# A change to a kernel

A Trainium2 kernel in Tile. Each change is traced through the code before it is run; then its result is given, and at the end why.

## The inputs

From the reference program:

~~~python
D_MODEL = 2048
BATCH = 1
SEQ = 512
DEPTH = 1
DEC_BATCH = 8
DEC_SEQ = 4
PAST_LEN = 2048
PAGE_SIZE = 128
HEAD_DIM = 128
N_MIX_HEADS = D_MODEL // HEAD_DIM
GMLP_GROUPS = N_MIX_HEADS // 4
GMLP_GW = HEAD_DIM
GMLP_W = GMLP_GROUPS * GMLP_GW
DIL_WINDOWS = (128, 512, 2048)
DIL_RATES = (1, 4, 16)
N_DIL = len(DIL_WINDOWS)
H_PER = (N_MIX_HEADS - GMLP_GROUPS) // N_DIL
N_ATTN_HEADS = N_DIL * H_PER
ATTN_W = N_ATTN_HEADS * HEAD_DIM
D_IN = 3 * ATTN_W + 2 * GMLP_W
D_OUT_MIX = H_PER * HEAD_DIM + GMLP_W
CHUNK = 128
QBLK = 128
D_FF = 4 * D_MODEL
NUM_BUCKETS = 32
MAX_EXACT = NUM_BUCKETS // 2
REL_MAX_DIST = 2048
EPS = 1e-6
kernel_name = "hymba_gmlp_dilated_window_decoder_step"
_drawn_inputs = setup_inputs
def setup_inputs(seed: int = 0) -> dict:
    key = jax.random.key(seed)
    ks = jax.random.split(key, 20)
    f32 = jnp.float32
    def nrm(k, shape, scale):
        return jax.random.normal(k, shape, f32) * scale
    def gain(k, shape):
        return 1.0 + nrm(k, shape, 0.02)
    return {
        "x_prompt": nrm(ks[0], (BATCH, SEQ, D_MODEL), 1.0),
        "x_sample": nrm(ks[1], (DEC_BATCH, DEC_SEQ, D_MODEL), 1.0),
        "cache_kv_w128": nrm(ks[2], (DEPTH, DEC_BATCH, 2, min(DIL_WINDOWS[0], PAST_LEN), H_PER, HEAD_DIM), 1.0),
        "cache_kv_w512": nrm(ks[3], (DEPTH, DEC_BATCH, 2, min(DIL_WINDOWS[1], PAST_LEN), H_PER, HEAD_DIM), 1.0),
        "cache_kv_w2048": nrm(ks[4], (DEPTH, DEC_BATCH, 2, min(DIL_WINDOWS[2], PAST_LEN), H_PER, HEAD_DIM), 1.0),
        "norm_mix": gain(ks[5], (DEPTH, D_MODEL)),
        "w_in": nrm(ks[6], (DEPTH, D_MODEL, D_IN), D_MODEL ** -0.5),
        "q_norm": gain(ks[7], (DEPTH, HEAD_DIM)),
        "k_norm": gain(ks[8], (DEPTH, HEAD_DIM)),
        "rel_bias": nrm(ks[9], (NUM_BUCKETS, N_ATTN_HEADS), 0.5),
        "gmlp_v_norm": gain(ks[10], (DEPTH, GMLP_W)),
        "gmlp_w": nrm(ks[11], (DEPTH, GMLP_GROUPS, CHUNK, CHUNK), CHUNK ** -0.5),
        "gmlp_b": gain(ks[12], (DEPTH, GMLP_GROUPS, CHUNK)),
        "w_out": nrm(ks[13], (DEPTH, D_OUT_MIX, D_MODEL), D_OUT_MIX ** -0.5),
        "norm_ffn": gain(ks[14], (DEPTH, D_MODEL)),
        "w_up": nrm(ks[15], (DEPTH, D_MODEL, D_FF), D_MODEL ** -0.5),
        "w_down": nrm(ks[16], (DEPTH, D_FF, D_MODEL), D_FF ** -0.5),
    }
def setup_inputs(seed=0):
    import zlib
    import numpy as np
    out = dict(_drawn_inputs(seed))
    spreads = {}
    factors = {'norm_mix': 2.683,
     'q_norm': 8.0,
     'k_norm': 3.807,
     'gmlp_v_norm': 2.7,
     'gmlp_b': 5.112,
     'norm_ffn': 3.269}
    for name, (base, spread) in spreads.items():
        noise = np.random.default_rng([zlib.crc32(name.encode()), seed]).standard_normal(out[name].shape)
        drawn = base * np.exp(spread * noise) if base else spread * noise
        out[name] = __import__('jax').numpy.asarray(drawn.astype(out[name].dtype))
    for name, factor in factors.items():
        out[name] = (out[name] * factor).astype(out[name].dtype)
    return out
~~~

## The kernel

This version passes the check below. Parts that the changes do not touch are left out, as marked.

~~~python
from contextlib import ExitStack
from functools import partial
from itertools import islice
import numpy as np
import concourse.bass as bass
import concourse.tile as tile
from concourse import mybir
from concourse._compat import with_exitstack
F32 = mybir.dt.float32
F32R = mybir.dt.float32r
BF16 = mybir.dt.bfloat16
AF = mybir.ActivationFunctionType
OP = mybir.AluOpType
AX = mybir.AxisListType
P = 128
D = 2048
KD = D // P
NP_ = 512
NS = 32
N = NP_ + NS
NH = N // 2
LA = 92
WA = NH + LA
LB = NH - LA
NW = 2 * WA + 2 * LB
NHEAD = 4
NG = 3
DFF = 4 * D
CHM = 8
NCH = DFF // (CHM * P)
EPS = 1e-6
AHEAD = 3
SCALE = P ** -0.5
NEG = -1e30
OUT_ORDER = [0, 1, 2, 4, 5, 6, 7, 3]
def halves(t):
    return t.rearrange("p (a b) -> p a b", a=2)
def block_cols(t, c):
    return t[:, :NP_].rearrange("p (r i) -> p r i", r=4)[:, :, 32 * c:32 * c + 32]
@with_exitstack
def hybrid_layer_kernel(ctx, tc, xT, w_in, w_out, w_up, w_down, kc1, kc23, vc1, vc23, gains, biasp,
                        biass, gw, gws, gb, consts, y, kout, vout, gvout):
    nc = tc.nc
    V, A, G, S = nc.vector, nc.scalar, nc.gpsimd, nc.sync
    mm, tr = nc.tensor.matmul, nc.tensor.transpose
    ctx.enter_context(tc.manual_schedule())
    cp = ctx.enter_context(tc.tile_pool(name="cp", bufs=1))
    wp = ctx.enter_context(tc.tile_pool(name="wp", bufs=2))
    big = ctx.enter_context(tc.tile_pool(name="big", bufs=1))
    dp = ctx.enter_context(tc.tile_pool(name="dp", bufs=1, space=bass.MemoryType.DRAM))
    ps = ctx.enter_context(tc.tile_pool(name="ps", bufs=1, space=bass.MemoryType.PSUM))
    srcs = [w_in[i] for i in range(w_in.shape[0])] + [w_out[i] for i in range(w_out.shape[0])]
    for c in range(NCH):
        srcs += [w_up[16 * c + i] for i in range(2 * CHM)] + [w_down[KD * c + i] for i in range(KD)]
    stream = Stream(srcs[4:])
    def load(src):
        raw = wp.tile([P, 8, P], F32, name="raw", bufs=3)
        S.dma_start(out=raw, in_=src)
        return raw
    def split_half(raw, j, copy=A.copy):
        wh = wp.tile([P, 4, P], F32R, name="wh", bufs=AHEAD + 1)
        wl = wp.tile([P, 4, P], F32R, name="wl", bufs=AHEAD + 1)
        r = raw[:, 4 * j:4 * j + 4, :]
        copy(wh, r)
        V.tensor_tensor(wl, r, wh.bitcast(F32), op=OP.subtract)
        return wh, wl
    def mm3(pt, w, j, act, start, stop):
        wh, wl = w
        ah, al = act
        for n, (wt, at) in enumerate(((wh, ah), (wh, al), (wl, ah))):
            for c in range(2):
                mm(pt[:, c, :NH], wt[:, j, :], at[:, c * NH:(c + 1) * NH],
                   start=start and n == 0, stop=stop and n == 2)
    def mm3_wide(pt, lc, w, j, act, start, stop):
        wh, wl = w
        mm(lc[:, :2 * LB], wh[:, j, :], act[:, 2 * WA:], start=start, stop=stop)
        for c in range(2):
            mm(pt[:, c, :WA], wh[:, j, :], act[:, c * WA:(c + 1) * WA], start=start, stop=False)
        for c in range(2):
            mm(pt[:, c, :NH], wl[:, j, :], act[:, c * WA:c * WA + NH], start=False, stop=stop)
    def product_wide(acts):
        pt, lc = main_psum(), small_psum()
        n = len(acts)
        for k in range(0, n, 4):
            if k == 4 and later:
                later.pop(0)()
            w = stream.get(load, split_half)
            for j in range(4):
                mm3_wide(pt, lc, w, j, acts[k + j], k + j == 0, k + j == n - 1)
        return pt, lc
    def low_parts(pt, lc):
        return ((slice(0, LA), pt[:, :, NH:WA]), (slice(LA, NH), halves(lc[:, :2 * LB])))
    def split_wide(act, src):
        hi = halves(act[:, :2 * WA])
        A.copy(hi[:, :, :NH], halves(src))
        for cols, dst in ((slice(0, LA), hi[:, :, NH:WA]), (slice(LA, NH), halves(act[:, 2 * WA:]))):
            V.tensor_tensor(dst, halves(src)[:, :, cols], hi[:, :, cols].bitcast(F32), op=OP.subtract)
    def product(pt, acts, between=None):
        n = len(acts)
        for k in range(0, n, 4):
            if k == 4 and later:
                later.pop(0)()
            if between is not None:
                between(k // 4)
            w = stream.get(load, split_half)
            for j in range(4):
                mm3(pt, w, j, acts[k + j], k + j == 0, k + j == n - 1)
    def main_psum():
        return ps.tile([P, 2, 512], F32, name="pt", bufs=2)
    def view(pt):
        return pt[:, :, :NH]
    def small_psum():
        return ps.tile([P, 512], F32, name="sm", bufs=2)
    def split(h, l, src):
        A.activation(h, src, AF.Copy)
        V.tensor_tensor(l, src, h.bitcast(F32), op=OP.subtract)
    cs = cp.tile([P, 160], F32, name="cs")
    gn = cp.tile([P, 38], F32, name="gn")
    ident, sel = cs[:, 0:128], cs[:, 128:160]
    ones = cp.tile([P, 32], F32, name="ones")
    rb = cp.tile([P, N], F32, name="rb")
    def sum_rows(ssq):
        pm = small_psum()
        for c in range(2):
            mm(pm[32 * c:32 * c + 32, :NH], ones, ssq[:, c * NH:(c + 1) * NH], start=True, stop=True)
        return pm
    def inv_rows(pool, pm, n, name, e2=None):
        vr = pool.tile([64, NH], F32, name="vr")
        V.tensor_scalar(vr, pm[:64, :NH], 1.0 / n, EPS, op0=OP.mult, op1=OP.add)
        if e2 is not None:
            V.tensor_scalar(e2, vr, EPS, None, op0=OP.mult)
        return rsqrt_rows(pool, vr, name)
    def rsqrt_rows(pool, v, name):
        y0, t = (pool.tile([64, NH], F32, name="rs", tag="tb", bufs=2) for _ in range(2))
        A.activation(t, v, AF.Sqrt)
        V.reciprocal(y0, t)
        V.scalar_tensor_tensor(t, y0, -0.5, v, op0=OP.mult, op1=OP.mult)
        V.tensor_tensor(t, t, y0, op=OP.mult)
        V.scalar_tensor_tensor(v, t, 1.5, y0, op0=OP.add, op1=OP.mult)
        rows = dp.tile([64, NH], F32, name=name)
        G.dma_start(out=rows, in_=v)
        return rows[:]
    def spread(dst, rows, j=0):
        G.dma_start(out=halves(dst), in_=bass.AP(tensor=rows.tensor, offset=rows.offset + j * NH,
                                                 ap=[[0, P], [32 * NH, 2], [1, NH]]))
    hh = [big.tile([P, N], F32R, name=f"hh{k}", tag=f"a{k}") for k in range(KD)]
    att = ExitStack()
    ap = att.enter_context(tc.tile_pool(name="ap", bufs=1))
    hl = [ap.tile([P, N], F32R, name=f"hl{k}") for k in range(KD)]
    e2 = ap.tile([64, NH], F32, name="e2")
    ej = ap.tile([P, 63], F32, name="ej")
    zt = [ap.tile([P, N], F32, name=f"z{j}", tag=f"z{j}") for j in range(6)]
    plan, later = Plan(1.9), []
    def vtile():
        return ap.tile([P, N], F32, name="v", bufs=2)
    S.dma_start(out=gn, in_=gains)
    V.memset(ones, 1.0)
    A.activation(rb[:, :32], ones, AF.Square)
    xs = [x for k in range(8) for x in (lambda t: (t[:, :N], t[:, N:]))(
        big.tile([P, NW], F32, name=f"x{k}", tag=f"c{k}"))]
    ssq = ap.tile([P, N], F32, name="ssq", tag="ss")
    pts = [main_psum() for _ in range(2)]
    raws = {}
    def first_load(m, c):
        if (m, c // 2) not in raws:
            raws[m, c // 2] = wp.tile([P, 8, P], F32, name="raw", bufs=3)
        j = slice(4 * (c % 2), 4 * (c % 2) + 4)
        S.dma_start(out=raws[m, c // 2][:, j, :], in_=w_in[2 * m + c // 2][:, j, :])
    def first_act(k):
        A.activation(hh[k], xs[k], AF.Copy, scale=gn[:, k:k + 1])
        V.scalar_tensor_tensor(hl[k], xs[k], gn[:, k:k + 1], hh[k].bitcast(F32), op0=OP.mult, op1=OP.subtract)
    def square(k):
        if k == 0:
            A.activation(ssq, xs[k], AF.Square)
        else:
            sq = ap.tile([P, N], F32, name="xq", tag="fb", bufs=3)
            A.activation(sq, xs[k], AF.Square)
            G.tensor_tensor(ssq, ssq, sq, op=OP.add)
    def x_mean():
        rows = inv_rows(ap, sum_rows(ssq), D, "xr", e2)
        spread(rb, rows)
    def first_mm(m, k, w):
        mm3(pts[m], w, k % 4, (hh[k], hl[k]), k == 0, k == KD - 1)
    for c in range(4):
        S.dma_start(out=xs[4 * c], in_=xT[4 * c])
        first_load(0, c)
        w0 = split_half(raws[0, c // 2], c % 2, copy=V.tensor_copy)
        first_act(4 * c)
        first_load(1, c)
        w1 = split_half(raws[1, c // 2], c % 2, copy=V.tensor_copy)
        for k in range(4 * c + 1, 4 * c + 4):
            S.dma_start(out=xs[k], in_=xT[k])
            first_act(k)
        if c < 3:
            for k in range(4 * c, 4 * c + 4):
                first_mm(0, k, w0)
                first_mm(1, k, w1)
    for m, w in enumerate((w0, w1)):
        for k in range(KD - 4, KD):
            first_mm(m, k, w)
    stream.fill(load, split_half, 3)
    cat = [big.tile([P, NW], F32R, name=f"cat{k}", tag=f"c{k}") for k in range(8)]
    cath, catl = [t[:, :N] for t in cat], [t[:, N:] for t in cat]
    G.dma_start(out=cs, in_=consts[:, :160])
    G.memset(ej, 0.0)
    G.memset(ej[:, 31:32], 1.0 / P)
    for k in range(KD):
        plan.at(k // 2, partial(square, k))
    plan.at(11, x_mean, 3.5)
    def in_tile(i):
        if i < 2:
            return pts[i]
        pt = main_psum()
        product(pt, list(zip(hh, hl)), lambda c: plan.step())
        return pt
    def quad(dst, src):
        for a in range(4):
            for b in range(4):
                G.tensor_copy(dst[32 * a:32 * a + 32, b:b + 1], src[32 * b:32 * b + 32, a:a + 1])
    def to_blocks(src):
        t = ap.tile([P, NP_], F32, name="tb", bufs=2)
        A.copy(t.rearrange("p (c r i) -> p r c i", c=4, r=4), src[:, :NP_].rearrange("p (r c i) -> p r c i", r=4, c=4))
        return t
    class Head:
        def __init__(self, h):
            self.h, self.vn, self.q4 = h, [], {}
            self.k, self.q = zt[0::2], zt[1::2]
        def start(self):
            at = plan.at
            at(0, self.norm, 3.5)
            at(3, partial(self.scale, 0), 1.6)
            at(6, partial(self.scale, 1), 1.6)
            at(6, self.scores_block)
            at(7, self.bias_block, 1.3)
            at(8, partial(self.scale, 2), 1.6)
            at(8, partial(self.scores_stride, 1))
            at(10, partial(self.scores_stride, 2))
            at(9, partial(self.bias_stride, 1), 0.65)
            at(11, partial(self.bias_stride, 2), 0.65)
            for g, n in enumerate((7, 9, 11)):
                at(n, partial(self.query, g))
            at(11, self.sample_new, 0.2)
# ... lines 243 to 254 left out
        def norm(self):
            vr = ap.tile([64, NH], F32, name="vr")
            V.tensor_tensor(vr, self.ms[:64, :NH], e2, op=OP.add)
            self.rows = rsqrt_rows(ap, vr, f"fr{self.h}")
            self.fb = [self.factor(j) for j in range(3)]
            self.bp = ap.tile([P, 4, P], F32, name="bp")
            G.dma_start(out=self.bp, in_=biasp[self.h])
            self.bs = ap.tile([NS, 480], F32, name="bs")
            G.dma_start(out=self.bs, in_=biass[self.h])
            self.ss = ap.tile([P, 15, P], F32, name="ss")
            self.sq = ps.tile([P, 512], F32, name="ms")
        def factor(self, j):
            fb = ap.tile([P, N], F32, name="fb", bufs=3)
            spread(fb, self.rows, j)
            return fb
        def scale(self, g):
            for j in (2 * g, 2 * g + 1):
                c = 36 + j % 2
                V.scalar_tensor_tensor(zt[j], zt[j], gn[:, c:c + 1], self.fb[j], op0=OP.mult, op1=OP.mult)
            if g < 2:
                self.fb += [self.factor(j) for j in ((3, 4), (5,))[g]]
            if g == 0:
                self.q0 = to_blocks(self.q[0])
            q4 = self.q4[g] = ap.tile([P, NS, 4], F32, name="q4", bufs=2)
            V.tensor_copy(q4, self.q[g][:, NP_:, None].to_broadcast([P, NS, 4]))
            G.dma_start(out=kout[g * NHEAD + self.h], in_=self.k[g])
        def sample_scores(self, g):
            mm(self.sq[:, 96 + g * P:96 + (g + 1) * P], self.q4[g].rearrange("p a b -> p (a b)"), ident,
               start=True, stop=True)
            mm(self.sq[:NS, g * NS:(g + 1) * NS], self.q[g][:, NP_:], self.k[g][:, NP_:], start=True, stop=True)
        def scores_block(self):
            self.sp = {}
            for lo in range(2):
                sp = self.sp[3 + lo] = small_psum()
                for b in range(lo, 4):
                    mm(sp[:, (b - lo) * P:(b - lo + 1) * P], self.q0[:, b * P:(b + 1) * P],
                       block_cols(self.k[0], b - lo), start=True, stop=True)
            self.sample_scores(0)
        def scores_stride(self, g):
            sp = self.sp[g] = small_psum()
            for r in range(4):
                c = slice(r * P, (r + 1) * P)
                mm(sp[:, c], self.q[g][:, c], self.k[g][:, c], start=True, stop=True)
            self.sample_scores(g)
        def bias(self, key, o, n, t):
            V.scalar_tensor_tensor(self.ss[:, o:o + n, :], self.sp[key][:, :n * P].rearrange("p (r c) -> p r c", r=n),
                                   SCALE, self.bp[:, t, None, :].to_broadcast([P, n, P]), op0=OP.mult, op1=OP.add)
        def bias_block(self):
            self.bias(3, 8, 4, 2)
            self.bias(4, 12, 3, 3)
        def bias_stride(self, g):
            self.bias(g, 4 * (g - 1), 4, g - 1)
        def query(self, g):
            if g == 0:
                self.qs = ap.tile([P, NG, P], F32, name="qs")
            A.copy(self.qs[:, g, :], self.sq[:, 96 + g * P:96 + (g + 1) * P])
        def sample_new(self):
            self.s32 = ap.tile([NS, 480], F32, name="s32")
            V.scalar_tensor_tensor(self.s32[:, 384:], self.sq[:NS, :96], SCALE, self.bs[:, 384:],
                                   op0=OP.mult, op1=OP.add)
        def maxima(self):
            mx = self.mx = ap.tile([P, 15], F32, name="mx")
            self.st = ap.tile([P, 6, 4], F32, name="st")
            V.tensor_reduce(mx[:, 8:15], self.ss[:, 8:15, :], axis=AX.X, op=OP.max)
            V.tensor_tensor(mx[:, 9:12], mx[:, 9:12], mx[:, 12:15], op=OP.max)
            quad(self.st[:, 0, :], mx[:, 8:12])
            V.tensor_reduce(mx[:, 0:8], self.ss[:, 0:8, :], axis=AX.X, op=OP.max)
        def maxima2(self):
            mb, mx = self.st[:, 0, :], self.mx
            V.tensor_tensor(mb, mb, mx[:, 0:4], op=OP.max)
            V.tensor_tensor(mb, mb, mx[:, 4:8], op=OP.max)
            V.tensor_scalar(mb, mb, -1.0, None, op0=OP.mult)
            quad(self.st[:, 1, :], mb)
            self.dn = ap.tile([P, 15], F32, name="dn")
        def stat(self, i, t):
            n = t % 4 if t < 12 else t - 11
            return self.st[:, i + (t >= 8), n:n + 1]
        def exps(self, lo, hi):
            for t in range(lo, hi):
                A.activation(self.ss[:, t, :], self.ss[:, t, :], AF.Exp, bias=self.stat(0, t), scale=1.0,
                             accum_out=self.dn[:, t:t + 1])
        def sums(self):
            da, dn = self.st[:, 3, :], self.dn
            V.tensor_copy(da[:, 0:1], dn[:, 8:9])
            V.tensor_tensor(da[:, 1:4], dn[:, 9:12], dn[:, 12:15], op=OP.add)
            quad(self.st[:, 2, :], da)
        def sums2(self):
            db, dn = self.st[:, 2, :], self.dn
            V.tensor_tensor(db, db, dn[:, 0:4], op=OP.add)
            V.tensor_tensor(db, db, dn[:, 4:8], op=OP.add)
            V.reciprocal(self.st[:, 4, :], db)
            quad(self.st[:, 5, :], self.st[:, 4, :])
        def weigh(self, n):
            for t in range(4 * n, min(4 * n + 4, 15)):
                A.activation(self.ss[:, t, :], self.ss[:, t, :], AF.Copy, scale=self.stat(4, t))
        def turn(self, n):
            c = 4 if n < 3 else 3
            tp = small_psum()
            for i in range(c):
                tr(tp[:, i * P:(i + 1) * P], self.ss[:, 4 * n + i, :], ident)
            pt = self.pt = ap.tile([P, 4, P], F32, name="ptr", bufs=2)
            A.copy(pt[:, :c, :], tp[:, :c * P].rearrange("p (r c) -> p r c", r=c))
            self.pts = getattr(self, "pts", []) + [pt]
        def values(self, n):
            if n == 0:
                self.po = ps.tile([P, 512], F32, name="po")
            for i in range(4 if n < 3 else 3):
                if n < 2:
                    mm(self.po[:, i * P:(i + 1) * P], self.vn[1 + n][:, i, :], self.pts[n][:, i, :],
                       start=n == 0 and i == 0, stop=False)
                else:
                    mm(block_cols(self.po, i + n - 2), self.vn[0][:, i, :], self.pts[n][:, i, :],
                       start=False, stop=n == 3 and i == 2)
        def store(self):
            c, l = cath[self.h], catl[self.h]
            A.activation(c[:, :NP_], self.po, AF.Copy)
            V.tensor_tensor(l[:, :NP_], self.po, c[:, :NP_].bitcast(F32), op=OP.subtract)
        def value_tile(self, g, t):
            if g == 0:
                self.vs = ap.tile([NS, NG, P], F32, name="vs", bufs=2)
# ... lines 375 to 378 left out
            vn = ap.tile([P, 4, P], F32, name=f"vn{g}")
# ... lines 380 to 384 left out
        def caches(self):
            out = []
            for i in range(16 * NG + 3):
                if i < 16 * NG:
                    g, c = divmod(i % (8 * NG), 8)
                    c1, c23 = (kc1, kc23) if i < 8 * NG else (vc1, vc23)
                    kt = ap.tile([P, 4, P], F32, name="kv", bufs=4)
# ... lines 392 to 402 left out
        def sample(self):
            sc = ap.tile([P, NG, 32], F32, name="sc")
            tiles = self.caches()
            for g, k0, kt in islice(tiles, 8 * NG):
                for i in range(4):
                    jk = ap.tile([P, P], BF16, name="jk", bufs=4)
# ... lines 409 to 415 left out
            sm = ap.tile([NS, 3], F32, name="sst")
# ... lines 417 to 422 left out
            pr = ap.tile([P, NG, 32], F32, name="pr")
            G.dma_start(out=pr.rearrange("p g k -> p (g k)"), in_=s32[:, :384])
            yield 2
            pn = ap.tile([NS, NG, NS], F32, name="pn")
            accs = [ap.tile([P, P], F32, name=f"ac{i}") for i in range(4)]
# ... lines 428 to 450 left out
            V.tensor_tensor(l[:, NP_:], tp[:, :NS], c[:, NP_:].bitcast(F32), op=OP.subtract)
    def norm_sum(head, j, sq):
        for c in range(2):
            mm(head.ms[32 * c:32 * c + 32, :NH], ej[:, 31 - j:63 - j], sq[:, c * NH:(c + 1) * NH],
               start=j == 0, stop=j == 5)
        if j == 5:
            plan.at(1, head.start)
    i = 0
    for h in range(NHEAD):
        head = Head(h)
        head.ms = ps.tile([P, 512], F32, name="ms")
# ... lines 462 to 476 left out
    gwt = ap.tile([P, 4, P], F32, name="gwt", tag="bp")
    gwst = ap.tile([NS, 4, NS], F32, name="gwst")
    trm = ap.tile([P, 160], F32, name="trm")
    gts = ap.tile([NS, 4, P], F32, name="gts")
    gsm = ap.tile([P, 4, NS], F32, name="gsm")
    def gate_start():
        rows = inv_rows(ap, sum_rows(ssq), 4 * P, "gr")
        fg = ap.tile([P, N], F32, name="fg", tag="fb", bufs=3)
        spread(fg, rows)
        G.dma_start(out=trm, in_=consts[:, 160:])
        G.dma_start(out=gwt, in_=gw)
        G.dma_start(out=gwst, in_=gws)
# ... lines 489 to 497 left out
    def gate_u(f, u):
        A.activation(u, u, AF.Gelu)
        gates[f]["u"] = u
    def gate_scale(f, fg):
        g = zt[f]
        V.scalar_tensor_tensor(g, g, gn[:, 32 + f:33 + f], fg, op0=OP.mult, op1=OP.mult)
        G.dma_start(out=gvout[f], in_=g[:, NP_:])
        if f == 0:
            tril, trils = trm[:, :P], trm[:NS, P:]
            V.tensor_tensor(gwt, gwt, tril[:, None, :].to_broadcast([P, 4, P]), op=OP.mult)
            V.tensor_tensor(gwst, gwst, trils[:, None, :].to_broadcast([NS, 4, NS]), op=OP.mult)
    def gate_block(f):
        gates[f]["blocks"] = to_blocks(zt[f])
    def gate_load(f):
        gbt = gates[f]["b"] = ap.tile([P, N], F32, name="gbt", tag="fb", bufs=3)
        G.dma_start(out=gbt, in_=gb[f:f + 1].partition_broadcast(P))
    def gate_turn(f):
        gt = gates[f]["t"] = ap.tile([P, 4, P], F32, name="gt", tag="ptr", bufs=2)
        tp = small_psum()
        for c in range(4):
            tr(tp[:, c * P:(c + 1) * P], gates[f]["blocks"][:, c * P:(c + 1) * P], ident)
        A.copy(gt, tp.rearrange("p (r c) -> p r c", r=4))
    def gate_sample_turn():
        tp = small_psum()
        for f in range(4):
            tr(tp[:NS, f * P:(f + 1) * P], zt[f][:, NP_:], ident)
        A.copy(gts, tp[:NS, :].rearrange("p (f d) -> p f d", f=4))
    def gate_sample_mix():
        tp = ps.tile([P, 512], F32, name="ms")
        for f in range(4):
            mm(tp[:, f * NS:(f + 1) * NS], gts[:, f, :], gwst[:, f, :], start=True, stop=True)
        A.copy(gsm, tp[:, :4 * NS].rearrange("p (f t) -> p f t", f=4))
    def gate_mix(f):
        po = gates[f]["po"] = ps.tile([P, 512], F32, name=("po", "ms")[f % 2])
        for c in range(4):
            mm(block_cols(po, c), gates[f]["t"][:, c, :], gwt[:, f, :], start=True, stop=True)
    def gate_add(f):
        g, gbt = zt[f], gates[f]["b"]
        V.tensor_tensor(g[:, :NP_], gates[f]["po"], gbt[:, :NP_], op=OP.add)
        V.tensor_tensor(g[:, NP_:], gsm[:, f, :], gbt[:, NP_:], op=OP.add)
        plan.at(1, partial(gate_done, f), 0.6)
    def gate_done(f):
        if "u" not in gates[f]:
            plan.at(1, partial(gate_done, f), 0.6)
            return
        g = zt[f]
        V.tensor_tensor(g, g, gates[f]["u"], op=OP.mult)
        split(cath[4 + f], catl[4 + f], g)
    def gate_gelu(f, g):
        A.activation(g, g, AF.Gelu)
        if f == 0:
            A.activation(ssq, g, AF.Square)
        else:
            sq = vtile()
            A.activation(sq, g, AF.Square)
            plan.at(1, partial(V.tensor_tensor, ssq, ssq, sq, op=OP.add))
    ssq = vtile()
    for f in range(4):
        pt = in_tile(i)
        i += 1
        g = zt[f]
        V.tensor_tensor(halves(g), view(pt), halves(rb), op=OP.mult)
        plan.at(1, partial(gate_gelu, f, g))
    plan.at(3, gate_start, 3.0)
    for f in range(4):
        pt = in_tile(i)
        i += 1
        u = vtile() if f == 2 else zt[4 + f % 2]
        V.tensor_tensor(halves(u), view(pt), halves(rb), op=OP.mult)
        plan.at(1, partial(gate_u, f, u))
    x1 = [big.tile([P, N], F32, name=f"x1{k}", tag=f"a{k}") for k in range(KD)]
    for m in range(KD):
        G.dma_start(out=x1[m], in_=xT[m])
    out_acts = [(cath[k], catl[k]) for k in OUT_ORDER]
    pts = [main_psum() for _ in range(2)]
    for part in range(2):
        if part:
            plan.drain()
        for pt in pts:
            if not part:
                plan.step()
            w = stream.get(load, split_half)
            for j in range(4):
                k = 4 * part + j
                mm3(pt, w, j, out_acts[k], k == 0, k == 7)
    att.close()
    ph = ctx.enter_context(tc.tile_pool(name="ph", bufs=1))
    xg = [ph.tile([P, NW], F32R, name=f"xg{k}") for k in range(KD)]
    ssq = ph.tile([P, N], F32, name="ssq2")
    for m in range(KD):
        if m < 2:
            pt = pts[m]
        else:
            pt = main_psum()
            product(pt, out_acts)
        V.tensor_tensor(halves(x1[m]), view(pt), halves(x1[m]), op=OP.add)
        t = ph.tile([P, N], F32, name="r", bufs=2)
        A.activation(t, x1[m], AF.Copy, scale=gn[:, 16 + m:17 + m])
        split_wide(xg[m], t)
        if m == 0:
            A.activation(ssq, x1[m], AF.Square)
        else:
            sq = ph.tile([P, N], F32, name="sq2", bufs=2)
            A.activation(sq, x1[m], AF.Square)
            V.tensor_tensor(ssq, ssq, sq, op=OP.add)
    later.append(lambda: spread(rb, inv_rows(ph, sum_rows(ssq), D, "x1r")))
    acts = [big.tile([P, NW], F32R, name=f"act{k}", tag=f"c{k}") for k in range(CHM)]
    for c in range(NCH):
        for f in range(CHM):
            pt, lc = product_wide(xg)
            r = ph.tile([P, N], F32, name="r", bufs=2)
            for cols, part in low_parts(pt, lc):
                A.copy(halves(r)[:, :, cols], part)
            V.tensor_tensor(halves(r), view(pt), halves(r), op=OP.add)
            V.scalar_tensor_tensor(r, r, 0.0, rb, op0=OP.max, op1=OP.mult)
            A.activation(r, r, AF.Square)
            split_wide(acts[f], r)
        for m in range(KD):
            pt, lc = product_wide(acts)
            for cols, part in low_parts(pt, lc):
                o = halves(x1[m])[:, :, cols]
                V.tensor_tensor(o, part, o, op=OP.add)
            V.tensor_tensor(halves(x1[m]), view(pt), halves(x1[m]), op=OP.add)
            if c == NCH - 1:
                G.dma_start(out=y[m], in_=x1[m])
class Stream:
    def __init__(self, srcs):
        self.srcs, self.raws, self.ready, self.done = srcs, [], [], 0
    def get(self, load, split):
        self.fill(load, split, AHEAD + 1)
        return self.ready.pop(0)
    def fill(self, load, split, ahead):
        n = len(self.srcs)
        while len(self.ready) < ahead and self.done < 2 * n:
            u = self.done // 2
            while len(self.raws) < min(u + 3, n):
                self.raws.append(load(self.srcs[len(self.raws)]))
            self.ready.append(split(self.raws[u], self.done % 2))
            self.done += 1
class Plan:
    def __init__(self, budget):
        self.now, self.budget, self.left, self.events, self.lanes = 0, budget, 0.0, [], []
    def at(self, slots, fn, cost=0.0):
        self.events.append((self.now + slots, fn, cost))
    def lane(self, slots, gen):
        self.lanes.append([self.now + slots, gen])
    def step(self):
        left = min(self.left, 0) + self.budget
        due = [e for e in self.events if e[0] <= self.now]
        self.events = [e for e in self.events if e[0] > self.now]
        for _, fn, cost in due:
            fn()
            left -= cost
        for lane in self.lanes:
            while lane[1] is not None and lane[0] <= self.now and left > 0:
                got = next(lane[1], None)
                if got is None:
                    lane[1] = None
                elif isinstance(got, int):
                    lane[0] = self.now + got
                else:
                    left -= got
        self.lanes = [lane for lane in self.lanes if lane[1] is not None]
        self.left = left
        self.now += 1
    def drain(self):
        while self.events or self.lanes:
            self.step()
def _constants():
    i = np.arange(P)
    tok = 4 * (i % 32) + i // 32
    c = np.zeros((P, 320), np.float32)
    c[:, 0:128] = np.eye(P)
    c[:, 128:160] = i[:, None] // 4 == np.arange(NS)[None, :]
    c[:, 160:288] = tok[:, None] <= tok[None, :]
    s = np.arange(NS)
    c[:NS, 288:320] = (s[:, None] % 8 == s[None, :] % 8) & (s[:, None] // 8 <= s[None, :] // 8)
    return c
def _bucket(dist):
    dist = np.asarray(dist)
    d = np.maximum(dist, 1).astype(np.float32)
    large = 16 + (np.log(d / 16) / np.log(2048 / 16) * 16).astype(np.int32)
    return np.where(dist < 16, dist, np.minimum(large, 31))
def _bias_tables(rel_bias):
    rel = np.concatenate([rel_bias, np.full((1, 12), NEG, np.float32)], axis=0)
    def take(dist, valid, g):
        idx = np.where(valid, _bucket(np.where(valid, dist, 0)), 32)
        return rel[idx][..., 4 * g:4 * g + 4]
    i = np.arange(P)
    sub = i[:, None] - i[None, :]
# ... lines 688 to 698 left out
    cache = [take(P + t[:, None] - j[None, :], j[None, :] >= t[:, None], 0),
             take(np.broadcast_to(4 * (P - j), (NS, P)), np.ones((NS, P), bool), 1),
             take(np.broadcast_to(16 * (P - j), (NS, P)), np.ones((NS, P), bool), 2)]
    cache = np.stack(cache, 0).reshape(3, NS, 4, 32, 4).transpose(4, 1, 2, 0, 3).reshape(4, NS, 384)
    same = b[:, None] == b[None, :]
    dt = t[:, None] - t[None, :]
    new = [take(dt, same & (dt >= 0), 0), take(dt, same & (dt == 0), 1), take(dt, same & (dt == 0), 2)]
    new = np.stack(new, 0).transpose(3, 1, 0, 2).reshape(4, NS, 96)
    return np.ascontiguousarray(biasp.transpose(2, 0, 1, 3)), np.concatenate([cache, new], axis=2)
def _units(w, kt, order=None):
    k, m = w.shape
    u = w.reshape(k // (kt * P), kt, P, m // P, P).transpose(3, 0, 2, 1, 4)
    if order is not None:
        u = u[order]
    return np.ascontiguousarray(u)
def _layout(x):
    xp = x["x_prompt"][0].reshape(P, 4, D).transpose(1, 0, 2).reshape(NP_, D)
    xa = np.concatenate([xp, x["x_sample"].transpose(1, 0, 2).reshape(NS, D)], axis=0)
    out = {"x": np.ascontiguousarray(xa.T).reshape(KD, P, N)}
    order = []
    for h in range(NHEAD):
        for g in range(NG):
            order += [12 + 4 * g + h, 4 * g + h]
        order += [24 + 4 * g + h for g in range(NG)]
    order += [40 + f for f in range(4)] + [36 + f for f in range(4)]
    out["w_in"] = _units(x["w_in"][0], 8, order).reshape(88, P, 8, P)
    wo = _units(x["w_out"][0], 8).reshape(16, P, 8, P)[:, :, OUT_ORDER]
    wo[:2] = wo[:2].reshape(2, P, 2, 4, P).transpose(2, 1, 0, 3, 4).reshape(2, P, 8, P)
    out["w_out"] = np.ascontiguousarray(wo)
    out["w_up"] = _units(x["w_up"][0], 8).reshape(128, P, 8, P)
    wd = _units(x["w_down"][0], 8)
    out["w_down"] = np.ascontiguousarray(wd.transpose(1, 0, 2, 3, 4)).reshape(NCH * KD, P, 8, P)
    c1 = x["cache_kv_w128"][0].reshape(8, 2, 4, 4, 8, 4, P)
    c4 = x["cache_kv_w512"][0].reshape(8, 2, 4, 4, 8, 4, 4, P)
    c16 = x["cache_kv_w2048"][0].reshape(8, 2, 4, 4, 8, 16, 4, P)[:, :, :, :, :, :4]
    for n, name in enumerate("kv"):
        out[name + "c1"] = np.ascontiguousarray(c1[:, n].transpose(4, 2, 0, 1, 3, 5))
        both = np.stack([c4[:, n], c16[:, n]], 0)
        out[name + "c23"] = np.ascontiguousarray(both.transpose(6, 0, 3, 5, 1, 2, 4, 7)).reshape(4, 2, 4, P, 8, P)
    out["gains"] = np.concatenate([
        x["norm_mix"][0].reshape(KD, P).T, x["norm_ffn"][0].reshape(KD, P).T,
        x["gmlp_v_norm"][0].reshape(4, P).T, x["k_norm"][0][:, None], x["q_norm"][0][:, None]], axis=1)
    out["biasp"], out["biass"] = _bias_tables(x["rel_bias"])
    i = np.arange(P)
    tok = 4 * (i % 32) + i // 32
    gw = x["gmlp_w"][0]
    out["gw"] = np.ascontiguousarray(gw[:, tok][:, :, tok].transpose(2, 0, 1))
    gws = np.zeros((NS, 4, NS), np.float32)
    for b in range(8):
# ... lines 748 to 750 left out
    pos = np.where(col < NP_, (4 * (col % P) + col // P) % P, (col - NP_) // 8)
    out["gb"] = np.ascontiguousarray(x["gmlp_b"][0][:, pos])
    out["consts"] = _constants()
    return out
_OUTS = {"y": (KD, P, N), "kout": (12, P, N), "vout": (12, P, N), "gvout": (4, P, NS)}
def kernel(**inputs):
    import concourse.bacc as _bacc
    from concourse.bass_utils import run_bass_kernel_spmd as _run
    nc = _bacc.Bacc("TRN2", target_bir_lowering=False, num_devices=1)
    arrays, args = {}, []
    for name, a in _layout({k: np.asarray(v) for k, v in inputs.items()}).items():
        a = np.ascontiguousarray(a)
        arrays[f"in_{name}_dram"] = a
        args.append((name, nc.dram_tensor(f"in_{name}_dram", a.shape, mybir.dt.from_np(a.dtype),
                                          kind="ExternalInput").ap()))
    for name, shape in _OUTS.items():
        args.append((name, nc.dram_tensor(f"out_{name}_dram", shape, F32, kind="ExternalOutput").ap()))
    args = dict(args)
    with tile.TileContext(nc) as tc:
        hybrid_layer_kernel(tc, args.pop("x"), **args)
    r = _run(nc, [arrays], core_ids=[0]).results[0]
    y, ko, vo, gv = (r[f"out_{n}_dram"] for n in _OUTS)
    def tokens(a):
        p = a[:NP_].reshape(4, P, -1).transpose(1, 0, 2).reshape(NP_, -1)
        return p, a[NP_:].reshape(4, 8, -1).transpose(1, 0, 2)
    yp, ys = tokens(y.reshape(D, N).T)
    outs_p, outs_s = [], []
    for g, win in enumerate((128, 512, 512)):
        kv = [tokens(o[4 * g:4 * g + 4].reshape(NHEAD * P, N).T) for o in (ko, vo)]
        outs_p.append(np.stack([p[NP_ - win:].reshape(win, NHEAD, P) for p, _ in kv])[None, None])
        outs_s.append(np.stack([s.reshape(8, 4, NHEAD, P) for _, s in kv], axis=1)[None])
    gvs = gv.reshape(NHEAD * P, 4, 8).transpose(2, 1, 0)[None]
    res = [yp.reshape(1, NP_, D), ys.reshape(8, 4, D), *outs_p, *outs_s, gvs]
    return tuple(np.ascontiguousarray(a) for a in res)
~~~

## The check

Each version is built for the chip and then run in the instruction-level simulator with its race detector on. The run must end, and the outputs must be finite and agree with the reference within bounds. A version can fail by a data race, a semaphore race, a deadlock, NaN or inf, wrong values, a read of memory that it has not written, or a refusal by the build. The simulator fills memory that was never written with NaN and refuses most reads of bytes that still belong to an earlier tile. Tile gives a tile its slot at its first write; tiles of one tag take their slots in the order in which the code first writes them, while other ready work may be reordered; a deadlock over slots is found when the kernel is built.

## Change 1, to the kernel above

~~~diff
--- before.py
+++ after.py
@@ -33,6 +33,11 @@
 SCALE = P ** -0.5
 NEG = -1e30
 OUT_ORDER = [0, 1, 2, 4, 5, 6, 7, 3]
+PAIRS = KD // 2
+M_ORDER = [m for k in range(PAIRS) for m in (k, k + PAIRS)]
+UPG = DFF // (2 * P)
+VB = 2 * P
+TERMS = {1: (0, 0), 2: (2, 1), 6: (5, 5), 7: (3, 4), 5: (4, 3), 4: (1, 6), 3: (6, 2)}
 def halves(t):
     return t.rearrange("p (a b) -> p a b", a=2)
 def block_cols(t, c):
@@ -46,20 +51,18 @@
     ctx.enter_context(tc.manual_schedule())
     cp = ctx.enter_context(tc.tile_pool(name="cp", bufs=1))
     wp = ctx.enter_context(tc.tile_pool(name="wp", bufs=2))
-    big = ctx.enter_context(tc.tile_pool(name="big", bufs=1))
+    mix = ExitStack()
+    sp = mix.enter_context(tc.tile_pool(name="sp", bufs=1, side="right"))
     dp = ctx.enter_context(tc.tile_pool(name="dp", bufs=1, space=bass.MemoryType.DRAM))
     ps = ctx.enter_context(tc.tile_pool(name="ps", bufs=1, space=bass.MemoryType.PSUM))
-    srcs = [w_in[i] for i in range(w_in.shape[0])] + [w_out[i] for i in range(w_out.shape[0])]
-    for c in range(NCH):
-        srcs += [w_up[16 * c + i] for i in range(2 * CHM)] + [w_down[KD * c + i] for i in range(KD)]
-    stream = Stream(srcs[4:])
+    stream = Stream([w_in[i] for i in range(4, w_in.shape[0])] + [w_out[i] for i in range(w_out.shape[0])])
     def load(src):
         raw = wp.tile([P, 8, P], F32, name="raw", bufs=3)
         S.dma_start(out=raw, in_=src)
         return raw
     def split_half(raw, j, copy=A.copy):
-        wh = wp.tile([P, 4, P], F32R, name="wh", bufs=AHEAD + 1)
-        wl = wp.tile([P, 4, P], F32R, name="wl", bufs=AHEAD + 1)
+        wh = sp.tile([P, 4, P], F32R, name="wh", bufs=AHEAD + 1)
+        wl = sp.tile([P, 4, P], F32R, name="wl", bufs=AHEAD + 1)
         r = raw[:, 4 * j:4 * j + 4, :]
         copy(wh, r)
         V.tensor_tensor(wl, r, wh.bitcast(F32), op=OP.subtract)
@@ -80,13 +83,9 @@
             mm(pt[:, c, :NH], wl[:, j, :], act[:, c * WA:c * WA + NH], start=False, stop=stop)
     def product_wide(acts):
         pt, lc = main_psum(), small_psum()
-        n = len(acts)
-        for k in range(0, n, 4):
-            if k == 4 and later:
-                later.pop(0)()
-            w = stream.get(load, split_half)
-            for j in range(4):
-                mm3_wide(pt, lc, w, j, acts[k + j], k + j == 0, k + j == n - 1)
+        w = downs.pop(0)
+        for j in range(8):
+            mm3_wide(pt, lc, w, j, acts[j], j == 0, j == 7)
         return pt, lc
     def low_parts(pt, lc):
         return ((slice(0, LA), pt[:, :, NH:WA]), (slice(LA, NH), halves(lc[:, :2 * LB])))
@@ -119,35 +118,37 @@
     ident, sel = cs[:, 0:128], cs[:, 128:160]
     ones = cp.tile([P, 32], F32, name="ones")
     rb = cp.tile([P, N], F32, name="rb")
+    e2 = cp.tile([64, NH], F32, name="e2")
     def sum_rows(ssq):
         pm = small_psum()
         for c in range(2):
             mm(pm[32 * c:32 * c + 32, :NH], ones, ssq[:, c * NH:(c + 1) * NH], start=True, stop=True)
         return pm
-    def inv_rows(pool, pm, n, name, e2=None):
+    def inv_rows(pool, pm, n, name, e2=None, times=None):
         vr = pool.tile([64, NH], F32, name="vr")
         V.tensor_scalar(vr, pm[:64, :NH], 1.0 / n, EPS, op0=OP.mult, op1=OP.add)
         if e2 is not None:
             V.tensor_scalar(e2, vr, EPS, None, op0=OP.mult)
-        return rsqrt_rows(pool, vr, name)
-    def rsqrt_rows(pool, v, name):
+        return rsqrt_rows(pool, vr, name, times)
+    def rsqrt_rows(pool, v, name, times=None):
         y0, t = (pool.tile([64, NH], F32, name="rs", tag="tb", bufs=2) for _ in range(2))
         A.activation(t, v, AF.Sqrt)
         V.reciprocal(y0, t)
         V.scalar_tensor_tensor(t, y0, -0.5, v, op0=OP.mult, op1=OP.mult)
         V.tensor_tensor(t, t, y0, op=OP.mult)
         V.scalar_tensor_tensor(v, t, 1.5, y0, op0=OP.add, op1=OP.mult)
+        if times is not None:
+            V.tensor_tensor(v, v, times, op=OP.mult)
         rows = dp.tile([64, NH], F32, name=name)
         G.dma_start(out=rows, in_=v)
         return rows[:]
     def spread(dst, rows, j=0):
         G.dma_start(out=halves(dst), in_=bass.AP(tensor=rows.tensor, offset=rows.offset + j * NH,
                                                  ap=[[0, P], [32 * NH, 2], [1, NH]]))
-    hh = [big.tile([P, N], F32R, name=f"hh{k}", tag=f"a{k}") for k in range(KD)]
     att = ExitStack()
     ap = att.enter_context(tc.tile_pool(name="ap", bufs=1))
+    hh = [ap.tile([P, N], F32R, name=f"hh{k}") for k in range(KD)]
     hl = [ap.tile([P, N], F32R, name=f"hl{k}") for k in range(KD)]
-    e2 = ap.tile([64, NH], F32, name="e2")
     ej = ap.tile([P, 63], F32, name="ej")
     zt = [ap.tile([P, N], F32, name=f"z{j}", tag=f"z{j}") for j in range(6)]
     plan, later = Plan(1.9), []
@@ -157,7 +158,7 @@
     V.memset(ones, 1.0)
     A.activation(rb[:, :32], ones, AF.Square)
     xs = [x for k in range(8) for x in (lambda t: (t[:, :N], t[:, N:]))(
-        big.tile([P, NW], F32, name=f"x{k}", tag=f"c{k}"))]
+        sp.tile([P, NW], F32, name=f"x{k}", tag=f"c{k}"))]
     ssq = ap.tile([P, N], F32, name="ssq", tag="ss")
     pts = [main_psum() for _ in range(2)]
     raws = {}
@@ -199,7 +200,7 @@
         for k in range(KD - 4, KD):
             first_mm(m, k, w)
     stream.fill(load, split_half, 3)
-    cat = [big.tile([P, NW], F32R, name=f"cat{k}", tag=f"c{k}") for k in range(8)]
+    cat = [sp.tile([P, NW], F32R, name=f"cat{k}", tag=f"c{k}") for k in range(8)]
     cath, catl = [t[:, :N] for t in cat], [t[:, N:] for t in cat]
     G.dma_start(out=cs, in_=consts[:, :160])
     G.memset(ej, 0.0)
@@ -565,9 +566,6 @@
         u = vtile() if f == 2 else zt[4 + f % 2]
         V.tensor_tensor(halves(u), view(pt), halves(rb), op=OP.mult)
         plan.at(1, partial(gate_u, f, u))
-    x1 = [big.tile([P, N], F32, name=f"x1{k}", tag=f"a{k}") for k in range(KD)]
-    for m in range(KD):
-        G.dma_start(out=x1[m], in_=xT[m])
     out_acts = [(cath[k], catl[k]) for k in OUT_ORDER]
     pts = [main_psum() for _ in range(2)]
     for part in range(2):
@@ -581,38 +579,162 @@
                 k = 4 * part + j
                 mm3(pt, w, j, out_acts[k], k == 0, k == 7)
     att.close()
-    ph = ctx.enter_context(tc.tile_pool(name="ph", bufs=1))
-    xg = [ph.tile([P, NW], F32R, name=f"xg{k}") for k in range(KD)]
-    ssq = ph.tile([P, N], F32, name="ssq2")
-    for m in range(KD):
-        if m < 2:
-            pt = pts[m]
+    up = ExitStack()
+    tp = up.enter_context(tc.tile_pool(name="tp", bufs=1, reuse_waits="tile"))
+    th = [tp.tile([P, 7, NH], F32R, name=f"th{k}") for k in range(PAIRS - 1)]
+    tl = [tp.tile([P, 7, NH], F32R, name=f"tl{k}") for k in range(PAIRS - 1)]
+    tmp = ExitStack()
+    xp = tmp.enter_context(tc.tile_pool(name="xp", bufs=1, reuse_waits="tile"))
+    x1d = [dp.tile([P, N], F32, name=f"x1d{m}") for m in range(KD)]
+    rd = [dp.tile([P, N], F32, name=f"rd{m}") for m in range(DFF // P)]
+    ssq = cp.tile([P, N], F32, name="ssq1")
+    x1 = {}
+    def x_load(m):
+        x1[m] = xp.tile([P, N], F32, name="x1", bufs=5)
+        G.dma_start(out=x1[m], in_=xT[m])
+    def residual(m, pt):
+        x = x1[m]
+        V.tensor_tensor(halves(x), view(pt), halves(x), op=OP.add)
+        if m == 0:
+            A.activation(ssq, x, AF.Square)
+        else:
+            sq = xp.tile([P, N], F32, name="sq")
+            A.activation(sq, x, AF.Square)
+            V.tensor_tensor(ssq, ssq, sq, op=OP.add)
+        G.dma_start(out=x1d[m], in_=x)
+    def first_scale():
+        pm = sum_rows(ssq)
+        v = xp.tile([64, NH], F32, name="vr")
+        V.tensor_scalar(v, pm[:64, :NH], 1.0 / (2 * P), None, op0=OP.mult)
+        V.scalar_tensor_tensor(v, e2, 1.0 / EPS, v, op0=OP.mult, op1=OP.add)
+        V.tensor_copy(e2, v)
+        spread(rb, rsqrt_rows(xp, v, "x1s"))
+        V.tensor_tensor(e2, e2, v, op=OP.mult)
+    def terms(k):
+        f = xp.tile([P, 8, NH], F32, name="f")
+        for dst, m in ((f[:, 0:8:7, :], k), (f[:, 1:3, :], k + PAIRS)):
+            V.scalar_tensor_tensor(dst, halves(x1[m]), gn[:, 16 + m:17 + m], halves(rb), op0=OP.mult, op1=OP.mult)
+        V.tensor_tensor(f[:, 3:5, :], f[:, 7:8, :].to_broadcast([P, 2, NH]), f[:, 0:3:2, :], op=OP.subtract)
+        V.tensor_tensor(f[:, 5, :], f[:, 2, :], f[:, 3, :], op=OP.subtract)
+        V.tensor_tensor(f[:, 6, :], f[:, 1, :], f[:, 5, :], op=OP.subtract)
+        A.copy(th[k], f[:, :7, :])
+        V.tensor_tensor(tl[k], f[:, :7, :], th[k].bitcast(F32), op=OP.subtract)
+    for m in M_ORDER[:2]:
+        x_load(m)
+    for i, m in enumerate(M_ORDER):
+        if i < 2:
+            pt = pts[i]
         else:
             pt = main_psum()
             product(pt, out_acts)
-        V.tensor_tensor(halves(x1[m]), view(pt), halves(x1[m]), op=OP.add)
-        t = ph.tile([P, N], F32, name="r", bufs=2)
-        A.activation(t, x1[m], AF.Copy, scale=gn[:, 16 + m:17 + m])
-        split_wide(xg[m], t)
-        if m == 0:
-            A.activation(ssq, x1[m], AF.Square)
-        else:
-            sq = ph.tile([P, N], F32, name="sq2", bufs=2)
-            A.activation(sq, x1[m], AF.Square)
-            V.tensor_tensor(ssq, ssq, sq, op=OP.add)
-    later.append(lambda: spread(rb, inv_rows(ph, sum_rows(ssq), D, "x1r")))
-    acts = [big.tile([P, NW], F32R, name=f"act{k}", tag=f"c{k}") for k in range(CHM)]
+        residual(m, pt)
+        if i == 1:
+            later.append(first_scale)
+        for k in {3: [0], 4: [1]}.get(i, [i // 2] if i % 2 and 4 < i < KD - 1 else []):
+            terms(k)
+        if i + 2 < KD:
+            x_load(M_ORDER[i + 2])
+    mix.close()
+    uw = ctx.enter_context(tc.tile_pool(name="uw", bufs=1, side="right", reuse_waits="tile"))
+    raws = []
+    def fetch(src):
+        raws.append(load(src))
+    def weights(width):
+        return [uw.tile([P, width], F32R, name=n, tag=n, bufs=2) for n in ("vh", "vl")]
+    def prepare():
+        raw = raws.pop(0).rearrange("p a b -> p (a b)")
+        vs = uw.tile([P, 4 * VB], F32, name="vs", bufs=2)
+        vh, vl = weights(7 * VB)
+        def part(t, i):
+            return t[:, i * VB:(i + 1) * VB]
+        def pair(t):
+            return t.rearrange("p (a b) -> p a b", a=2)
+        A.copy(vh[:, :3 * VB], raw[:, VB:])
+        V.tensor_tensor(pair(vs[:, :2 * VB]), raw[:, None, :VB].to_broadcast([P, 2, VB]), pair(raw[:, VB:3 * VB]),
+                        op=OP.add)
+        V.tensor_tensor(part(vs, 2), part(vs, 1), part(raw, 1), op=OP.add)
+        V.tensor_tensor(part(vs, 3), part(vs, 2), part(raw, 3), op=OP.add)
+        A.copy(vh[:, 3 * VB:], vs)
+        V.tensor_tensor(vl[:, :3 * VB], raw[:, VB:], vh[:, :3 * VB].bitcast(F32), op=OP.subtract)
+        V.tensor_tensor(vl[:, 3 * VB:], vs, vh[:, 3 * VB:].bitcast(F32), op=OP.subtract)
+        return vh, vl
+    th.append(uw.tile([P, 7, NH], F32R, name="th7"))
+    tl.append(uw.tile([P, 7, NH], F32R, name="tl7"))
+    for i in range(3):
+        fetch(w_up[i])
+    ready = [prepare()]
+    terms(PAIRS - 1)
+    tmp.close()
+    yp = up.enter_context(tc.tile_pool(name="yp", bufs=1, reuse_waits="tile"))
+    later.append(lambda: spread(rb, inv_rows(yp, sum_rows(ssq), D, "x1r", times=e2)))
+    pa, pb = main_psum(), main_psum()
+    q5, q4, q3 = small_psum(), ps.tile([P, 512], F32, name="ms"), ps.tile([P, 512], F32, name="po")
+    qs = {n: t[:, :NH] for n, t in ((1, pa[:, 0]), (2, pa[:, 1]), (6, pb[:, 0]), (7, pb[:, 1]), (5, q5), (4, q4),
+                                     (3, q3))}
+    n_up = w_up.shape[0]
+    for u in range(n_up):
+        p, g = divmod(u, 4)
+        if u + 3 < n_up:
+            fetch(w_up[u + 3])
+        if u + 1 < n_up:
+            ready.append(prepare())
+        if later and g == 0:
+            later.pop(0)()
+        vh, vl = ready.pop(0)
+        for n, (v, t) in TERMS.items():
+            for j in range(2):
+                k = 2 * g + j
+                c = slice(v * VB + j * P, v * VB + (j + 1) * P)
+                first, last = k == 0, k == PAIRS - 1
+                mm(qs[n], vh[:, c], th[k][:, t, :], start=first, stop=False)
+                mm(qs[n], vh[:, c], tl[k][:, t, :], start=False, stop=False)
+                mm(qs[n], vl[:, c], th[k][:, t, :], start=False, stop=last)
+        if g == 3:
+            w = yp.tile([P, NH], F32, name="w", bufs=2)
+            r1, r2 = (yp.tile([P, N], F32, name="r", bufs=4) for _ in range(2))
+            A.copy(w, qs[1])
+            V.tensor_tensor(r1[:, :NH], qs[2], w, op=OP.add)
+            V.tensor_tensor(w, qs[6], w, op=OP.subtract)
+            V.tensor_tensor(r2[:, :NH], qs[7], w, op=OP.add)
+            V.tensor_tensor(w, qs[5], w, op=OP.add)
+            V.tensor_tensor(r2[:, NH:], qs[5], r2[:, :NH], op=OP.add)
+            V.tensor_tensor(r2[:, :NH], qs[4], r2[:, :NH], op=OP.add)
+            V.tensor_tensor(r1[:, NH:], qs[3], w, op=OP.subtract)
+            for i, r in enumerate((r1, r2)):
+                V.scalar_tensor_tensor(r, r, 0.0, rb, op0=OP.max, op1=OP.mult)
+                A.activation(r, r, AF.Square)
+                G.dma_start(out=rd[2 * p + i], in_=r)
+    up.close()
+    fp = ctx.enter_context(tc.tile_pool(name="fp", bufs=1, reuse_waits="tile"))
+    def act_load(m):
+        r = fp.tile([P, N], F32, name="rl", bufs=4)
+        G.dma_start(out=r, in_=rd[m])
+        act = fp.tile([P, NW], F32R, name=f"act{m % 16}")
+        split_wide(act, r)
+        return act
+    def down_weights():
+        raw = raws.pop(0).rearrange("p a b -> p (a b)")
+        vh, vl = weights(8 * P)
+        A.copy(vh, raw)
+        V.tensor_tensor(vl, raw, vh.bitcast(F32), op=OP.subtract)
+        downs.append([t.rearrange("p (a b) -> p a b", b=P) for t in (vh, vl)])
+    downs = []
+    n_down = w_down.shape[0]
+    for i in range(3):
+        fetch(w_down[i])
+    acts = [act_load(m) for m in range(CHM)]
+    down_weights()
+    x1 = [fp.tile([P, N], F32, name=f"x1{m}") for m in range(KD)]
+    for m in range(KD):
+        G.dma_start(out=x1[m], in_=x1d[m])
     for c in range(NCH):
-        for f in range(CHM):
-            pt, lc = product_wide(xg)
-            r = ph.tile([P, N], F32, name="r", bufs=2)
-            for cols, part in low_parts(pt, lc):
-                A.copy(halves(r)[:, :, cols], part)
-            V.tensor_tensor(halves(r), view(pt), halves(r), op=OP.add)
-            V.scalar_tensor_tensor(r, r, 0.0, rb, op0=OP.max, op1=OP.mult)
-            A.activation(r, r, AF.Square)
-            split_wide(acts[f], r)
+        following = []
         for m in range(KD):
+            u = c * KD + m
+            if u + 3 < n_down:
+                fetch(w_down[u + 3])
+            if u + 1 < n_down:
+                down_weights()
             pt, lc = product_wide(acts)
             for cols, part in low_parts(pt, lc):
                 o = halves(x1[m])[:, :, cols]
@@ -620,6 +742,9 @@
             V.tensor_tensor(halves(x1[m]), view(pt), halves(x1[m]), op=OP.add)
             if c == NCH - 1:
                 G.dma_start(out=y[m], in_=x1[m])
+            elif m % 2:
+                following.append(act_load((c + 1) * CHM + m // 2))
+        acts = following
 class Stream:
     def __init__(self, srcs):
         self.srcs, self.raws, self.ready, self.done = srcs, [], [], 0
@@ -722,10 +847,11 @@
         order += [24 + 4 * g + h for g in range(NG)]
     order += [40 + f for f in range(4)] + [36 + f for f in range(4)]
     out["w_in"] = _units(x["w_in"][0], 8, order).reshape(88, P, 8, P)
-    wo = _units(x["w_out"][0], 8).reshape(16, P, 8, P)[:, :, OUT_ORDER]
+    wo = _units(x["w_out"][0], 8).reshape(16, P, 8, P)[M_ORDER][:, :, OUT_ORDER]
     wo[:2] = wo[:2].reshape(2, P, 2, 4, P).transpose(2, 1, 0, 3, 4).reshape(2, P, 8, P)
     out["w_out"] = np.ascontiguousarray(wo)
-    out["w_up"] = _units(x["w_up"][0], 8).reshape(128, P, 8, P)
+    wu = x["w_up"][0].reshape(2, 4, 2, P, UPG, 2, P)[:, :, :, :, :, ::-1]
+    out["w_up"] = np.ascontiguousarray(wu.transpose(4, 1, 3, 0, 5, 2, 6)).reshape(4 * UPG, P, 8, P)
     wd = _units(x["w_down"][0], 8)
     out["w_down"] = np.ascontiguousarray(wd.transpose(1, 0, 2, 3, 4)).reshape(NCH * KD, P, 8, P)
     c1 = x["cache_kv_w128"][0].reshape(8, 2, 4, 4, 8, 4, P)
~~~

### Trace

1. The hunks in order.
 - Constants: `PAIRS` = 8, `M_ORDER` = 0,8,1,9,…, `UPG` = 32, `VB` = 256, and the `TERMS` table.
 - Pools: `big` goes. `sp` (right side) takes tags `c0..c7` and `wh`/`wl`. `stream` covers only `w_in` and `w_out`.
 - `product_wide` takes its weights from `downs`. `e2` moves from `ap` to `cp`, `hh` from `big` to `ap`. `rsqrt_rows` gains `times`.
 - After `att.close()`: pools `tp`, `xp`, `uw`, `yp`, `fp`; DRAM tiles `x1d`, `rd`; a new `cp` tile `ssq1`; a seven-product up projection in seven PSUM banks; a down projection with reloaded activations.
 - Host: `w_out` and `w_up` are reordered.

2. Do the seven products equal the four block products? The host reverses the column axis and transposes by `(4, 1, 3, 0, 5, 2, 6)`. With W[row half][column half], the raw blocks are therefore W01, W00, W11, W10. `vh` parts 0–2 are W00, W11, W10. The sums are 3: W00+W01, 4: W01+W11, 5: W00+W01+W11, 6: all four.
 In `terms`, f0 = X00, f7 = X01, f1 = X10, f2 = X11, f3 = X01−X00, f4 = X01−X11, f5 = X11−X01+X00, f6 = X10−f5.
 Row by row:
 - q2+q1 = W00X00+W10X10.
 - w = q6−q1. q7+w = W01X00+W11·f5, and adding q4 = W11(X10−f5) gives W01X00+W11X10.
 - q5 added before q4 gives W01X01+W11X11.
 - w+q5 = (W01+W11)X11+W00(X11−X01), and q3 minus that is W00X01+W10X11.
 All four are right, and `rd[2 * p + i]` matches column half i of group p.

3. Scaling. `first_scale` forms v from `ssq` of m = 0 and 8 (256 rows) plus `e2`/EPS. `V.tensor_copy(e2, v)` keeps v, `rsqrt_rows` turns v into v^-1/2, and `V.tensor_tensor(e2, e2, v, op=OP.mult)` leaves sqrt(v). `times=e2` later multiplies the true inverse norm by sqrt(v), which cancels the prescale. Apart from `first_scale` itself, the old `e2` has its last reader in the heads' `norm`, traced no later than `plan.drain()`, before this point. Closed.

4. When is `first_scale` called? It is appended at i = 1. At i = 2, `product` pops it at k = 4, before `residual` of the third tile changes `ssq`. `terms(0)` at i = 3 follows it. The second `later` entry is popped at u = 0, g = 0, after `terms(7)` has read the old `rb` and after all 16 squares.

5. Can the five `x1` slots block? At trip i, tile i+2 takes the slot of tile i−3. At i = 3 that is tile 0, read by `terms(0)` just before. At i = 4 it is tile 1, done. At i = 5 it is tile 2, read by `terms(1)` at i = 4. At i = 9 it is tile 6, read by `terms(3)` at i = 7. At i = 13 it is tile 10, read by `terms(5)` at i = 11. Every last read precedes the write that needs the slot.

6. PSUM. `pt` 2×2 banks, `sm` 2, `ms` 1, `po` 1: eight. Each of the seven q products has its own bank, with start only at k = 0 on the first matmul and stop at k = 7 on the last. The Trainium skill (PSUM) says a first matmul clears bits over the whole bank on the quadrants it writes, here all of them, so for these products one open group per bank is what matters, and that holds. `sum_rows` at u = 0 writes its `sm` tile before `q5` is first written; two slots serve both. Each VectorE combine has one PSUM input, the other being `w` or `r`.

7. Weight rings. Raw units 0, 1, 2 are loaded and unit 0 prepared. At u = 0 `fetch` takes slot 0, whose readers were in `prepare`, then unit 1 is prepared into the second `vh`/`vl`. At u = 1 unit 2 needs unit 0's slot, whose matmuls were issued in trip 0. At u = 127 nothing is fetched. The down phase uses the same distances, and `downs` holds at most two. `act{m % 16}` alternates two sets of eight, and m+16 meets tiles last read a chunk earlier.

8. Space in the late phases. `tp` 14×7616 = 106,624; `xp` 10,880+2176+1088+2176+8704 = 25,024; `uw` 8192+28,672+15,232 = 52,096; `cp`+`wp` 6360+12,288. Together 202,392, which fits in about 208 KiB. `sp` at 51,200 is smaller than `uw`; `fp` (113,152) is smaller than `tp`+`xp`.

9. Space in the attention phase, in bytes per partition. `cp` is open throughout, so its new `ssq1` counts here too.
 - `cp`: cs 640, gn 152, ones 128, rb 2176, e2 1088, ssq1 2176 = 6360. `wp`: 3×4096 = 12,288.
 - `sp`: 8×4352 + 8×2048 = 51,200.
 - `ap`: hh and hl 69,632; ej 252; z 13,056; v 4352; ss 7680; fb 6528; vr 1088; tb 4096; bp 2048; bs 1920; q4 1024; qs 1536; s32 1920; mx, st, dn 216; ptr 4096; vs 3072; vn0–2 6144; kv 8192; sc 384; jk 1024; sst 12; pr 384; pn 384; ac 2048; gwst 512; trm 640; gts 2048; gsm 512. The sum is 144,800.
 Total 6360+12,288+51,200+144,800 = 214,648.

10. Does the earlier version agree with this count? There `cp` 3096, `wp` 28,672, `big` 69,632, `ap` 144,800−34,816+1088 = 111,072: 212,472. The Trainium skill (SBUF) gives 224 KiB active less 16 KiB of descriptor scratch, about 208 KiB = 212,992. The old total fits with a few hundred bytes left, which agrees with its pass. The moves of `hh`, `e2`, `wh`/`wl` and the `c` tags sum to zero; the only net growth is `ssq1`, 2176. The new total is 1656 over, before rounding or any tile in left-out lines (parts of `caches`, `sample`, `start`, `value_tile`), which could only add.

11. Could `ssq1` use space that `ap` has given back? It is written as `ssq = cp.tile([P, N], F32, name="ssq1")`. `cp` opened before `wp` and `ap`, with `bufs=1`, and the tile has its own tag, so no other `cp` tile lends it a slot. If a pool's room is the sum of its tags reserved from its opening, the growth falls in the attention phase. `side="right"` for `sp` only moves an edge; left 163,448 and right 51,200 would still have to meet within about 208 KiB. Only a pool that grows after `ap` closes would escape, and the printed lines do not show that.

12. Weighing. Arithmetic, slot order, PSUM groups and weight rings all close. The one open fault is the attention-phase total, more than 1600 bytes past the limit, caused by `ssq1` in the outermost pool. It would be met at the build, before any run. The forecast is a refusal for lack of space; the remaining doubt is the exact limit and how a long-lived pool is sized.

Verdict before the run: the build refuses it (chance of passing: 32 in 100).

### Result

The version was refused by the build.

~~~text
ValueError: Not enough space for pool "ap" with 141.4375 kb per partition, max_allocated=0 in MemoryType.SB. There was 139.625 kb per partition left
  Pool allocated at kernel.py:149
  line 896, in kernel: hybrid_layer_kernel(tc, args.pop("x"), **args)
~~~

## Trying a fix

Steps 9 to 12 found it: `ssq1` in `cp`. "ap" needs 141.4375 kb, 144,832 bytes, against 142,976 left: short 1856, below the tile's 2176. A repair must give `ssq1` a pool opened after `att.close()` and alive until `x1r`; `tp` is both, while `xp` closes earlier.

~~~diff
--- before.py
+++ after.py
@@ -588,5 +588,5 @@
     x1d = [dp.tile([P, N], F32, name=f"x1d{m}") for m in range(KD)]
     rd = [dp.tile([P, N], F32, name=f"rd{m}") for m in range(DFF // P)]
-    ssq = cp.tile([P, N], F32, name="ssq1")
+    ssq = tp.tile([P, N], F32, name="ssq1")
     x1 = {}
     def x_load(m):
~~~

Without `ssq1` in `cp`, "ap" has 142,976 + 2176 = 145,152 bytes for its 144,832, leaving 320. The late total stays as counted in step 8, since `cp` loses what `tp` gains. `tp` stays open past the `x1r` reduction at u = 0, the last read of `ssq`. The refusal came before any simulation, so a fault in values, slots or races in the new phases may still be hidden; the products and orders recounted here show none. Chance of passing: 80 in 100.

The patched version passed the check.

The run confirms that the patched version builds, runs clean and agrees with the reference; it was not run on a chip. It cures the fault: `ssq1` now takes its room after `ap` has closed, with no check loosened. Its bytes in `tp` are bytes that `ap` held, so its first write has to wait for the last use of the `ap` tiles there, which a place in `cp` would not have asked for. It gives up no part of the change. The forecast's "A repair must give `ssq1` a pool opened after `att.close()`" was too strong: freeing at least 1856 bytes in the pools open in the attention phase would also have met this refusal. The spare 320 bytes in the forecast are arithmetic that a pass alone does not measure. No other printed place needs mending.

## Why change 1 failed

The rule that decides the case comes from the message: a pool's whole size must fit beside the pools open with it, and a tile counts in its pool even before its first write. Before the change, the sum of squares for the second norm was in `ph`, opened after `att.close()`, so it took no room from `ap`. `tp` restores that separation.

On a chip. The build refuses this version, so no program exists and nothing reaches a chip.

The trace in hindsight. The forecast was right. Steps 9 and 10 decided it. "1656 over" in step 10 is stated before rounding, and the message's shortfall is 1856. Of the 200 bytes between, 32 are rounding in `ap` and 8 come from `gn` (152 to 160 bytes); the other 160 the printed lines do not explain. Step 11 left open whether a pool's room is reserved in full from its opening; the message settles that `ssq1` counts against `ap`. Step 10 allowed for tiles in left-out lines, but the message's size for `ap` matches the printed tiles after rounding, so nothing there points to more.

To carry over. When a change makes a pool larger, by a tile with a new tag, a larger tile or more `bufs`, count the added bytes in every phase in which that pool is open, even if the tile is first written in a later one. Round each tile up to 32 bytes when the margin is a few hundred bytes.
